# A change to a kernel

A Trainium2 kernel in raw Bass. Each change is traced through the code before it is run; then its result is given, and at the end why.

## The inputs

From the reference program:

~~~python
D_MODEL = 1024
BATCH = 1
SEQ = 256
DEPTH = 2
HEAD_DIM = 64
MEM_HEADS = 4
MEM_WIDTH = MEM_HEADS * HEAD_DIM
SB_HEADS = (D_MODEL - MEM_WIDTH) // (2 * HEAD_DIM)
MOBA_HEADS = SB_HEADS
SB_WIDTH = SB_HEADS * HEAD_DIM
MOBA_WIDTH = MOBA_HEADS * HEAD_DIM
MIX_WIDTH = SB_WIDTH + MOBA_WIDTH + MEM_WIDTH
IN_COLS = 4 * SB_WIDTH + 4 * MOBA_WIDTH + 2 * MEM_WIDTH
MEM_LEN = 256
SB_BLOCK = 128
MOBA_BLOCK = 256
MOBA_TOPK = 3
MOBA_Q_CHUNK = 64
ROPE_THETA = 500000.0
ROPE_DIMS = HEAD_DIM // 4
NORM_EPS = 1e-6
NEG_INF = -1e30
DEPTH_2 = 1
BLOCK = 128
N_META = 16
META_PAD = BLOCK - N_META
WINDOW = 128
ROPE_THETA_2 = 10000.0
RMS_EPS = 1e-6
NEG_INF_2 = -1e30
SWA_Q_HEADS = 16
SWA_KV_HEADS = 4
SWA_GROUP = SWA_Q_HEADS // SWA_KV_HEADS
SWA_WIDTH = SWA_Q_HEADS * HEAD_DIM
DIFF_HEADS = 8
DIFF_V_DIM = 2 * HEAD_DIM
DIFF_WIDTH = DIFF_HEADS * DIFF_V_DIM
D_FF = ((8 * D_MODEL // 3 + 255) // 256) * 256
QA_COLS = SWA_Q_HEADS * HEAD_DIM
KA_COLS = SWA_KV_HEADS * HEAD_DIM
def setup_inputs(seed=0):
    out = dict(first_inputs(seed))
    for name, value in second_inputs(seed + 1).items():
        if name != "x":
            out[name + "_2"] = value
    return out
def setup_inputs(seed=0):
    import zlib
    import numpy as np
    out = dict(_drawn_inputs(seed))
    spreads = {}
    factors = {'norm_g': 3.161,
     'mem_norm_g': 8.0,
     'attn_sink_2': 64.0,
     'diff_subln_gain_2': 3.383,
     'post_mix_gain_2': 3.394,
     'pre_ffn_gain_2': 3.45,
     'post_ffn_gain_2': 16.605}
    for name, (base, spread) in spreads.items():
        noise = np.random.default_rng([zlib.crc32(name.encode()), seed]).standard_normal(out[name].shape)
        drawn = base * np.exp(spread * noise) if base else spread * noise
        out[name] = __import__('jax').numpy.asarray(drawn.astype(out[name].dtype))
    for name, factor in factors.items():
        out[name] = (out[name] * factor).astype(out[name].dtype)
    return out
~~~

## The kernel

This version passes the check below. Parts that the changes do not touch are left out, as marked.

~~~python
import math
from collections import deque
from contextlib import ExitStack
import numpy as np
import concourse.bass as bass
from concourse import mybir
F32 = mybir.dt.float32
F32R = mybir.dt.float32r
BF16 = mybir.dt.bfloat16
ACT = mybir.ActivationFunctionType
ALU = mybir.AluOpType
AX = mybir.AxisListType
P = 128
D = 1024
T = 256
NT = T // P
KC = D // P
DEPTH = 2
DH = 64
MEM_HEADS = 4
MEMW = MEM_HEADS * DH
SBW = (D - MEMW) // 2
ROPE1 = DH // 4
THETA1, THETA2 = 500000.0, 10000.0
EPS = 1e-6
NEG = -1e30
META = 16
QUAD = 32
META_LOAD = (2, 2, 2, -4, 4)
KVH = 4
QA, KA, VA = 1024, 256, 256
QB = KB = VB = 1024
IN2 = QA + KA + VA + QB + KB + VB + 2 * D
DIFF_HEADS = 8
DFF = ((8 * D // 3 + 255) // 256) * 256
LAMBDA_INIT = 0.8 - 0.6 * math.exp(-0.3 * 0)
SCALE = DH ** -0.5
NSLOT = 5
LATE_SLOTS = (5, 6, 7, 8, 9)
NRAW = 4
UK = 2
NSTAGE = 3
NGAIN = 2
SMALL_BANK = 6
SMALL = 6
SPLIT_AHEAD = 3
SPLIT_LAST = ("diff", "mb", "wo", "bswa", "mkv")
C_ID, C_TRI, C_ONE = 0, 128, 256
C_COS1 = 384
C_SIN1 = C_COS1 + NT * ROPE1
C_COS2 = C_SIN1 + NT * ROPE1
C_SIN2 = C_COS2 + NT * DH
C_COSM = C_SIN2 + NT * DH
C_SINM = C_COSM + DH
C_END = C_SINM + DH
B_ID, B_SB, B_LOW, B_UP, B_END = 0, 128, 256, 384, 512
def constant_tables():
    f = np.zeros((P, C_END), np.float32)
    j = np.arange(P)
    f[:, C_ID:C_ID + P] = np.eye(P)
    f[:, C_TRI:C_TRI + P] = -(j[:, None] >= j[None, :]).astype(np.float32)
    def angles(pos, theta, dims):
        inv = np.float32(theta) ** (-np.arange(dims // 2, dtype=np.float32) * np.float32(2.0)
                                    / np.float32(dims))
        a = pos.astype(np.float32)[:, None] * inv.astype(np.float32)[None, :]
        c, s = np.cos(a.astype(np.float64)), np.sin(a.astype(np.float64))
        return np.concatenate([c, c], 1), np.concatenate([-s, s], 1)
    for t in range(NT):
        c, s = angles(t * P + j, THETA1, ROPE1)
        f[:, C_COS1 + t * ROPE1:C_COS1 + (t + 1) * ROPE1] = c
        f[:, C_SIN1 + t * ROPE1:C_SIN1 + (t + 1) * ROPE1] = s
        c, s = angles(META + t * P + j, THETA2, DH)
        f[:, C_COS2 + t * DH:C_COS2 + (t + 1) * DH] = c
        f[:, C_SIN2 + t * DH:C_SIN2 + (t + 1) * DH] = s
    c, s = angles(np.arange(META), THETA2, DH)
    f[:META, C_COSM:C_COSM + DH] = c
    f[:META, C_SINM:C_SINM + DH] = s
    return f
KINDS = {
    "sb": dict(n=512, q=0, k=128, v=256, g=384, heads=2, qw=128),
    "mb": dict(n=512, q=0, k=128, v=256, g=384, heads=2, qw=128),
    "mem": dict(n=512, q=0, g=256, heads=4, qw=256),
    "swa": dict(n=384, q=0, k=256, v=384, heads=4, qw=256),
    "diff": dict(n=384, q=0, k=128, v=256, heads=1, qw=128),
}
class Plan:
    def __init__(self):
        self.groups, self.steps, self.units = [], [], []
        self.bank_user = {}
        self.count = dict.fromkeys(("attn", "evac_act", "evac_dve", "jobs", "softs", "sbs", "outs", "batches",
                                    "his", "gated", "roped", "pts", "blends", "norms", "rstd", "norm_done",
                                    "groups", "silus", "turns", "scales", "tms", "used", "halves"), 0)
    def next(self, name, n=1):
        self.count[name] += n
        return self.count[name]
    def group(self, kind, banks, units, **kw):
        g = dict(kind=kind, banks=banks, t_done=[], free=[], **kw)
        if kind in KINDS:
            g["ga"] = self.next("attn") - 1
            g["by"] = "evac_act"
        elif kind == "mkv":
            g["by"] = "evac_act"
        else:
            g["by"] = None if kind in ("wo2", "fout") else "evac_dve"
        g["prev"] = [self.bank_user.get(b) for b in banks]
        for t, b in enumerate(banks):
            self.bank_user[b] = (g, t)
        g["units"] = [dict(loads=loads, operand=operand, chunks=chunks, g=g, first=(n == 0),
                           last=(n == len(units) - 1))
                      for n, (chunks, loads, operand) in enumerate(units)]
        self.groups.append(g)
        return g
SLOTS = {
    "sb": dict(turn_qk=(0.75,), gate=(1.25, 2.25), scores=(3, 3), later=(4.5, 4.5), out=(7.5, 7.5),
               turn_mix=(8.5,)),
    "mb": dict(turn_mix=(6.5,), turn_qk=(2.5,), gate=(2.25, 4.25), scores=(3, 3), soft=(3.5, 3.5), turn_p=(4.5, 4.5),
               out=(5.5, 5.5)),
    "mem": dict(turn_qk=(1,), gate=(0.25, 2.25), scores=(1.75, 1.75, 4.25, 4.25), soft=(2.25, 2.25, 4.75, 4.75),
                turn_p=(4, 4, 6.5, 6.5),
                out=(5.25, 5.25, 7.5, 7.5), turn_mix=(8.5,)),
    "swa": dict(turn_qk=(3, 3), scores=(4.45, 4.45, 6.45, 6.45), soft=(4.95, 4.95, 6.95, 6.95),
                scale=(5.95, 7.95), turn_p=(6.5, 6.5, 8.5, 8.5), turn_tm=(6.5, 8.5), out_t=(7.5, 9.5),
                mix_t=(7.95, 9.95)),
    "diff": dict(turn_qk=(1.5, 3), scores=(4.25, 4.25), soft=(4.75, 4.75), blend=(6.75,), turn_p=(8.25,), out=(9.5,),
                 turn_mix=(10.75,)),
}
def attention_slots(g):
    slots = {}
    jobs = [dict(g=g, a=a) for a in range(4)]
    for a in (0, 2):
        jobs[a]["mate"] = jobs[a + 1]
    pairs = [dict(g=g, c=n, heads=(jobs[2 * n], jobs[2 * n + 1])) for n in range(2)]
    for what, places in SLOTS[g["kind"]].items():
        for n, at in enumerate(places):
            if what == "turn_qk":
                s = dict(g=g, part=n)
            elif what == "gate":
                s = dict(g=g, t=n)
            elif what == "turn_mix":
                s = dict(g=g)
            elif what in ("scale", "turn_tm", "out_t", "mix_t"):
                s = pairs[n]
            else:
                s = jobs[n]
            slots.setdefault(at, []).append((what, s))
    return slots
def lay_out(timeline):
    due, steps = {}, []
    clock = 0.0
    order = []
    ahead = SPLIT_AHEAD
    free, user = deque(range(NSLOT)), {}
    for what, arg in timeline:
        if what == "more_slots":
            for slot in arg:
                free.appendleft(slot)
        elif what in ("unit", "unit_a") or (what == "flush" and arg and "chunks" in arg):
            slot = free.popleft()
            arg["slot"], arg["before"] = slot, user.get(slot, -1)
            user[slot] = len(order)
            free.append(slot)
            order.append(arg)
    begun = ended = split = 0
    held = len(order)
    def splits(most=len(order)):
        nonlocal split
        while split < min(most, held) and split < begun + ahead and order[split]["before"] < ended:
            steps.append(("split", order[split]))
            split += 1
    def part(name, u):
        nonlocal clock, begun, ended
        g = u["g"]
        tile = 0 if name == "unit" else 1
        if tile == 0:
            assert order[begun] is u
            begun += 1
        steps.append((name, u))
        if name == "unit_end":
            assert order[ended] is u
            ended += 1
        if g["kind"] not in SPLIT_LAST:
            splits()
        if u["last"] and (g["by"] or g["kind"] == "gates"):
            steps.append(("evac", dict(g=g, t=tile)))
            if g["kind"] in ("mb", "swa", "diff") and tile == 1:
                steps.append(("rope", dict(g=g)))
        if u["last"] and g["kind"] in KINDS and name == "unit_end":
            for at, some in attention_slots(g).items():
                due.setdefault(clock + 0.5 + at, []).extend(some)
        clock += 0.5
        for k in sorted(k for k in due if k <= clock):
            steps.extend(due.pop(k))
        if g["kind"] in SPLIT_LAST:
            splits()
    for what, arg in timeline:
        if what == "splits":
            splits(arg)
        elif what == "hold":
            held = len(order) if arg is None else order.index(arg)
        elif what == "ahead":
            ahead = arg
        elif what == "more_slots":
            continue
        elif what == "unit":
            part("unit", arg)
            part("unit_end", arg)
        elif what == "unit_a":
            part("unit", arg)
        elif what == "unit_b":
            part("unit_end", arg)
        elif what == "meta":
            steps.append((what, dict(g=arg, chunks=(0, KC))))
            if not arg.get("evac_later"):
                steps.append(("evac", dict(g=arg, t=0)))
        elif what == "flush":
            rest = [step for k in sorted(due) for step in due.pop(k)]
            assert [step[0] for step in rest].count("turn_mix") <= 1
            for step in rest:
                between = arg is not None and step[0] == "turn_mix"
                for n in range(2):
                    if n:
                        steps.append(step)
                    if between and arg["g"]["kind"] == "metakv":
                        steps.append(("meta", dict(g=arg["g"], chunks=(n * KC // 2, (n + 1) * KC // 2))))
                    elif between:
                        part(("unit", "unit_end")[n], arg)
        else:
            steps.append((what, arg))
    assert not due and begun == ended == split == len(order)
    return steps
def number(pl, steps):
    slot_dmas = [0] * NRAW
    reader = {}
    probs_reader = {}
    outs_of_pt = []
    meta_turned = {}
    x_ready = [(f"s_x{t}", 16) for t in range(NT)]
    xn_ready = {}
    mem_ready = [("s_mem", 16 * NT)] * NT
    ring_free = []
    last_mem = None
    km_ready = 0
    other_ready = {}
    gate_before = {}
    def ring(s, free, of=""):
        n = len(ring_free)
        s[of + "bank"] = SMALL_BANK + n % 2
        s[of + "bank_free"] = ring_free[n - 2] if n >= 2 else None
        ring_free.append(free)
    for what, s in steps:
        g = s.get("g") if isinstance(s, dict) else None
        if what in ("unit", "unit_end"):
            tile = 0 if what == "unit" else 1
            for c in range(*s["chunks"]):
                reader[(s["operand"] if s["operand"] != "f" else "m", c % KC, tile)] = s
            if what == "unit_end":
                s["ended"] = True
            if s["last"]:
                if tile:
                    g["t_done"].append(("unit_used", s["u"] + 1))
                else:
                    g["t_done"].append(("group_done", pl.next("groups")))
        elif what == "split":
            u = len(pl.units)
            s["u"], s["raw"] = u, u % NRAW
            slot_dmas[s["raw"]] += 16 * sum(1 if load[1] == 1 else UK for load in s["loads"])
            s["landed"] = slot_dmas[s["raw"]]
            s["width"] = sum(reps * width for _, reps, _, _, _, _, width in s["loads"])
            pl.units.append(s)
        elif what == "evac":
            t = s["t"]
            g["free"].append(pl.next(g["by"]))
            if g["kind"] == "mkv":
                s["mem_before"] = last_mem
            if g["kind"] == "wo":
                x_ready[t] = ("evac_dve", g["free"][t])
            elif g["kind"] == "metakv":
                meta_kv_ready = g["free"][-1]
            elif g["kind"] == "bdiff":
                xn_ready[(g["n"], t)] = ("evac_dve", g["free"][t])
            elif g["kind"] == "ffn":
                g["silu"] = g.get("silu", []) + [pl.next("silus")]
        elif what == "meta":
            s["jobs"] = pl.count["jobs"]
            if s["chunks"][1] == KC:
                g["t_done"].append(("meta_done", g["n"] + 1))
        elif what == "rope":
            g["roped"] = pl.next("roped")
        elif what == "rope_meta":
            s["roped"] = pl.next("roped")
            s["ready"] = meta_kv_ready
        elif what == "gate":
            s["n"] = pl.next("gated") - 1
            s["before"] = gate_before.get(s["t"])
            gate_before[s["t"]] = s["n"] + 1
        elif what == "scores":
            s["j"] = j = pl.next("jobs") - 1
            s["p_free"] = probs_reader.get(j % 4)
            s["meta_out"] = meta_turned.get(j % 2)
            if g["kind"] == "sb":
                s["sb"] = pl.next("sbs") - 1
            else:
                s["soft"] = pl.next("softs") - 1
            if g["kind"] == "mem":
                g["km_ready"] = km_ready
            g["last_scores"] = j + 1
        elif what == "turn_qk":
            s["batch"] = pl.next("batches") - 1
            s["turned"] = pl.next("turns")
            ring(s, ("turned", s["turned"]))
            g["qk_ready"] = s["turned"]
        elif what == "turn_mk":
            s["batch"] = pl.next("batches") - 1
            s["turned"] = pl.next("turns")
            ring(s, ("turned", s["turned"]))
            km_ready = s["turned"]
            s["mem_before"] = last_mem
        elif what == "blend":
            s["blended"] = pl.next("blends")
            probs_reader[(s["j"] + 1) % 4] = ("blended", s["blended"])
        elif what == "turn_p":
            s["batch"] = pl.next("batches") - 1
            s["pt"] = pl.next("pts") - 1
            ring(s, ("pt_ready", s["pt"] + 1))
            s["pt_free"] = outs_of_pt[s["pt"] - 2] if s["pt"] >= 2 else None
            probs_reader[s["j"] % 4] = ("tp_done", s["batch"] + 1)
            if g["kind"] == "diff":
                meta_turned[s["j"] % 2] = s["pt"] + 1
        elif what == "scale":
# ... lines 330 to 366 left out
        elif what in ("norm", "addnorm", "metanorm"):
# ... lines 368 to 385 left out
            else:
                other_ready[t] = done
        if what in ("turn_norm", "turn_meta", "turn_f", "turn_mix"):
            s["batch"] = pl.next("batches") - 1
            if what != "turn_meta":
# ... lines 391 to 407 left out
def make_plan(W):
    pl = Plan()
    line = []
    def cols(w, rows, *ranges):
        return (w, rows, ranges)
    def add(gi):
        line.extend(("unit", u) for u in gi["units"])
    def units_of(loads_of, operand):
        return [((c, c + UK), loads_of(c), operand) for c in range(0, KC, UK)]
    def norm(what="norm", **kw):
        N = dict(**kw)
        return [(what, dict(norm=N, t=t)) for t in range(1 if what == "metanorm" else NT)]
    def norm_turns(source, dest, t):
        return [("turn_norm", dict(source=source, dest=dest, t=t, c=c)) for c in range(0, KC, 4)]
    def half(N, g, t):
        return ("half", dict(norm=N[0][1]["norm"], g=g, t=t))
    w1 = [W["w_in"][layer] for layer in range(DEPTH)]
    pairs = 0
    def banks():
        nonlocal pairs
        pairs += 1
        return (0, 1) if pairs % 2 else (2, 3)
    def memory_norm():
        return (norm(source="mem", dest="mem_n"),
                [turn for t in range(NT) for turn in norm_turns("mem_n", "m", t)])
    def key_group(layer, where):
        return pl.group("mkv", where, units_of(
            lambda c: [(0, 1, W["w_mem_kv"][layer], c, 0, 0, 2 * MEMW)], "m"), layer=layer)
    def side(gi, extra):
        for n, u in enumerate(gi["units"]):
            line.append(("unit", u))
            line.extend(extra.get(n, []))
    def head_group(layer, kind, p, where=None):
        base = {"sb": 0, "mb": 4 * SBW, "mem": 8 * SBW}[kind]
        if kind == "mem":
            def loads(c):
                return [(0, 1, w1[layer], c, base, 0, 512)]
            mix = [("mix", 6), ("mix", 7)]
        else:
            def loads(c):
                return [(0, 4, w1[layer], c, base + p * P, SBW, P)]
            mix = [("mix", {"sb": 0, "mb": 3}[kind] + p)]
        return pl.group(kind, where or banks(), units_of(loads, "h"), layer=layer, pair=p, mix=mix)
    metas = []
    def meta_group(n):
        c0 = ([QA] + [QA + KA + VA + QB + k * 512 for k in range(4)])[n]
        return pl.group("metakv", ({3: 4}.get(n, 2 + n % 2),), [], n=n, c0=c0)
# ... lines 455 to 527 left out
        def loads(c, kv=kv):
            return [(0, 1, w2, c, kv * 256, 0, 256), (256, 2, w2, c, QA + kv * DH, KA, DH)]
# ... lines 530 to 538 left out
    for d in range(DIFF_HEADS):
        def loads(c, d=d):
            return [(0, 3, w2, c, QA + KA + VA + d * P, QB, P)]
        add(pl.group("diff", (0, 1), units_of(loads, "h"), d=d, mix=[("m", d)]))
    for n in range(2):
        add(pl.group("bswa", (0, 1), units_of(
# ... lines 545 to 580 left out
    def hidden(j, banks):
        return pl.group("ffn", banks, units_of(
            lambda c: [(0, 2, W["w_ffn_in_2"], c, j * 256, DFF, 256)], "h"), j=j)
    f0, f1 = hidden(0, (4, 5)), hidden(1, (0, 1))
    fo = [pl.group("fout", (n, 2 + n), [], n=n) for n in range(2)]
    def outs_of(j):
        return [dict(loads=[(0, 1, W["w_ffn_out_2"], 2 * j, n * 512, 0, 512)],
                     operand="f", chunks=(2 * j, 2 * j + UK), g=fo[n],
                     first=(j == 0), last=(j == nf - 1)) for n in range(2)]
# ... lines 590 to 621 left out
        after = sum(what in ("unit", "unit_a") or (what == "flush" and arg is not None and "chunks" in arg)
                    for what, arg in line[:at])
# ... lines 624 to 629 left out
def build(nc, A, out):
    W = dict(w_in=[A["w_in"][i] for i in range(DEPTH)], w_mem_kv=[A["w_mem_kv"][i] for i in range(DEPTH)],
# ... lines 632 to 635 left out
    U, STEPS = pl.units, pl.steps
    cf_dram = nc.inline_tensor(constant_tables(), name="const_f32").ap()
    ctx = ExitStack()
    with ctx:
        def sb(name, shape, dt=F32):
            return ctx.enter_context(nc.sbuf_tensor(name, shape, dt))
        def sem(name):
            return ctx.enter_context(nc.semaphore(name))
        psum = ctx.enter_context(nc.psum_tensor("psum", [P, 8, 512], F32))
# ... lines 645 to 652 left out
        with ExitStack() as memory:
            m_tiles = [memory.enter_context(nc.sbuf_tensor(name, [P, KC, T], F32R)) for name in ("m_hi", "m_lo")]
# ... lines 655 to 675 left out
        with ExitStack() as attention:
            def early(name, shape):
                return attention.enter_context(nc.sbuf_tensor(name, shape, F32))
# ... lines 679 to 688 left out
        def weights(u):
            if u["slot"] in LATE_SLOTS:
                n = u["slot"] - LATE_SLOTS[0]
                return w_hi2[:, n], w_lo2[:, n]
            return w_hi0[:, u["slot"]], w_lo0[:, u["slot"]]
# ... lines 694 to 701 left out
        SRC = {"x": x, "xn": xn, "mem": mem_v, "mem_n": mem_n}
# ... lines 703 to 725 left out
        negmax = sem("negmax")
        probs_ready = sem("probs_ready")
# ... lines 728 to 756 left out
        SEM = dict(s_x0=s_x[0], s_x1=s_x[1], s_small=s_small, s_meta=s_meta,
# ... lines 758 to 761 left out
        def wait(eng, what):
            if what is not None:
                eng.wait_ge(SEM[what[0]], what[1])
        def rows(w, c):
            return w[c * P:(c + UK) * P, :].rearrange("(k p) n -> p k n", p=P)
# ... lines 767 to 805 left out
        def load_gain(eng, n):
            src, slot = gain_loads[n]
            if n >= NGAIN:
                eng.wait_ge(*gain_freed[n - NGAIN])
            eng.dma_start(gain[:, slot, :], src.partition_broadcast(P).rearrange("p a n -> p (a n)"))\
               .then_inc(s_gain[slot] if n else s_gain_first, 16)
        def bank_free(eng, g, t):
            prev = g["prev"][t]
            if prev is not None and prev[0]["by"]:
                eng.wait_ge(SEM[prev[0]["by"]], prev[0]["free"][prev[1]])
# ... lines 816 to 832 left out
        def mixed_before(ga):
            last = [g["mixed"] for g in by_ga.values() if g["ga"] < ga and g["ga"] % 2 == ga % 2 and "mixed" in g]
            return max(last)
# ... lines 836 to 878 left out
            def link(ins):
                order[0] += 1
                ins.then_inc(pool_order, 1)
                pool.wait_ge(pool_order, order[0])
# ... lines 883 to 984 left out
        def _(pe):
            def spin(times, n):
                for _ in range(times):
                    nc.tensor.matmul(psum[:, 5, 0:n], p_t[:, 0, 0:P], p_t[:, 0, 0:n], start=True, stop=True,
                                     skip_group_check=True)
# ... lines 990 to 992 left out
            def turn(pairs):
                for o, i, n in pairs:
                    last = nc.tensor.transpose(o, i, cf[0:n, C_ID:C_ID + n])
                last.then_inc(tp_done, 1)
            where = {}
            for i, (what, s) in enumerate(STEPS):
# ... lines 999 to 1064 left out
                elif what == "turn_qk":
                    g = s["g"]
                    K = KINDS[g["kind"]]
# ... lines 1068 to 1091 left out
                elif what == "scores" and "mate" in s:
# ... lines 1093 to 1105 left out
                    def mm(o, l, r, start, stop=True):
                        return nc.tensor.matmul(o, l, r, start=start, stop=stop, skip_group_check=True)
                    idb = cb[:, B_ID:B_ID + P]
                    def query(h):
                        lo = 64 * (h["a"] % 2)
                        qoff = (h["a"] // 2) * T if kind in ("swa", "mem") else 0
                        return qk[lo:lo + 64, g["ga"] % 2, qoff:qoff + T]
                    def key(h):
                        lo = 64 * (h["a"] % 2)
                        if kind == "mem":
                            return km_t[lo:lo + 64, h["a"] // 2, :]
                        return qk[lo:lo + 64, g["ga"] % 2, koff:koff + (T + META if kind in ("swa", "diff") else T)]
                    if kind == "sb":
                        for h in pair:
# ... lines 1120 to 1122 left out
                        for h in pair:
                            S = psum[:, 4 + h["j"] % 2]
                            mm(S[:, 0:P], idb, cb[:, B_SB:B_SB + P], False, False)
                            mm(S[:, T:T + P], idb, cb[:, B_SB:B_SB + P], False, True).then_inc(scores_done, 1)
                    elif kind == "mb":
# ... lines 1128 to 1131 left out
                        for h in pair:
                            S = psum[:, 4 + h["j"] % 2]
# ... lines 1134 to 1141 left out
                    else:
                        for t in range(NT):
                            for h in pair:
                                last = mm(psum[:, 2 + 2 * (h["j"] % 2) + t, 0:T + META],
                                          query(h)[:, t * P:(t + 1) * P], key(h), True, kind == "diff")
                                if kind == "diff" and t == NT - 1:
                                    last.then_inc(scores_done, 1)
                        if kind == "swa":
# ... lines 1150 to 1156 left out
                elif what == "later":
                    j = s["j"]
                    pe.wait_ge(sb_soft, s["sb"] + 1)
                    S = psum[:, 4 + j % 2]
# ... lines 1161 to 1163 left out
                    nc.tensor.matmul(S[:, P:T], cf[:, C_ONE:C_ONE + P], r[:, T:384], start=False, stop=True,
                                     skip_group_check=True).then_inc(sb_sum, 1)
                elif what == "turn_p":
                    g = s["g"]
                    kind, j, b = g["kind"], s["j"], s["batch"]
                    wait(pe, s["bank_free"])
                    if kind == "diff":
                        pe.wait_ge(blended, s["blended"])
                    elif kind == "swa":
# ... lines 1173 to 1178 left out
                    todo = [(psum[:, s["bank"], n * P:(n + 1) * P], pr[:, t, k * P:(k + 1) * P], P)
                            for n, (t, k) in enumerate(blocks)]
                    if kind == "diff":
                        todo += [(psum[0:META, 2 + 2 * (j % 2) + t, 384:512], pr[:, t, T:T + META], P)
                                 for t in range(NT)]
# ... lines 1184 to 1207 left out
                elif what == "out":
                    g = s["g"]
                    kind, j, o = g["kind"], s["j"], s["o"]
                    vs = stage[:, g["ga"] % NSTAGE]
                    wide = P if kind == "diff" else DH
                    if kind == "mem":
                        vs, v0 = mkv, MEMW + s["a"] * DH
                    else:
                        v0 = KINDS[kind]["v"] + (s["a"] * DH if kind in ("sb", "mb") else 0)
                    if kind == "diff":
                        vm = gflat[:, META_VB + g["d"] * P:META_VB + (g["d"] + 1) * P]
                    if kind == "sb":
# ... lines 1220 to 1228 left out
                    for t in range(NT):
                        dst = psum[:, s["out_bank"], t * wide:(t + 1) * wide]
                        for n, (blk, kt) in enumerate(blocks[t]):
                            end = n == len(blocks[t]) - 1 and kind != "diff"
                            last = nc.tensor.matmul(dst, src[:, blk * P:(blk + 1) * P], vs[:, kt, v0:v0 + wide],
                                                    start=(n == 0), stop=end)
                        if kind == "diff":
                            last = nc.tensor.matmul(dst, p_tm[:, s["pt"] % 2, t * P:(t + 1) * P], vm,
                                                    start=False, stop=True)
                    last.then_inc(out_done, 1)
                elif what == "turn_mix":
                    g = s["g"]
                    b = s["batch"]
# ... lines 1242 to 1254 left out
        def _(act):
            order = [0]
            def link(ins):
                order[0] += 1
                ins.then_inc(act_order, 1)
                act.wait_ge(act_order, order[0])
            def split(u):
                act.wait_ge(w_landed[u["raw"]], u["landed"])
                if u["before"] >= 0:
                    act.wait_ge(unit_used, u["before"] + 1)
                if u["slot"] in LATE_SLOTS:
                    act.wait_ge(out_done, pl.count["outs"])
                    act.wait_ge(out_used, pl.count["used"])
                    act.wait_ge(roped, pl.count["roped"])
                n = u["width"]
                nc.scalar.activation(weights(u)[0][:, :, 0:n], raw[:, u["raw"], :, 0:n], ACT.Copy)\
                    .then_inc(hi_ready, 1)
            nc.scalar.preload_act_table_set("natural_log_exp_and_others")
            act.wait_ge(eps_set, 1)
            for i, (what, s) in enumerate(STEPS):
# ... lines 1275 to 1289 left out
                elif what in ("norm", "metanorm"):
# ... lines 1291 to 1303 left out
                    nc.scalar.activation(rs, ss, ACT.Exp, scale=-0.5).then_inc(rstd_ready, 1)
                elif what in ("turn_norm", "turn_f", "turn_mix"):
                    b = s["batch"]
                    act.wait_ge(tp_done, b + 1)
# ... lines 1308 to 1310 left out
                elif what == "evac":
# ... lines 1312 to 1316 left out
                    if kind in KINDS:
                        K = KINDS[kind]
# ... lines 1319 to 1360 left out
                elif what in ("scores", "soft"):
                    g = s["g"]
                    kind, j = g["kind"], s["j"]
                    if (kind != "sb") != (what == "soft"):
                        continue
                    wait(act, s["p_free"])
                    if kind == "sb":
                        S = psum[:, 4 + j % 2, 0:384]
# ... lines 1369 to 1373 left out
                    else:
                        act.wait_ge(negmax, s["soft"] + 1)
                        stt = stats[:, j % 4]
                        for t in range(NT):
# ... lines 1378 to 1388 left out
                elif what == "later":
# ... lines 1390 to 1392 left out
                    nc.scalar.activation(pr, psum[:, 4 + j % 2, 0:384], ACT.Exp).then_inc(probs_ready, 1)
                elif what == "turn_p":
                    kind = s["g"]["kind"]
                    act.wait_ge(tp_done, s["batch"] + 1)
# ... lines 1397 to 1399 left out
                    last = nc.scalar.activation(p_t[:, s["pt"] % 2, 0:n], psum[:, s["bank"], 0:n], ACT.Copy)
                    if kind == "diff":
                        b0 = 2 + 2 * (s["j"] % 2)
                        last = nc.scalar.activation(p_tm[0:META, s["pt"] % 2, :].rearrange("p (t q) -> p t q", t=NT),
# ... lines 1404 to 1411 left out
                elif what == "mix_t":
# ... lines 1413 to 1415 left out
                    nc.scalar.activation(S_hi[name][:, c, :], psum[:, s["out_bank"], 0:T], ACT.Copy)\
                        .then_inc(turned_hi, 1)
                elif what == "out" and s["g"]["kind"] == "diff":
                    act.wait_ge(out_done, s["o"] + 1)
                    d = s["g"]["d"]
# ... lines 1421 to 1430 left out
        def _(dve):
            order = [0]
            def link(ins):
                order[0] += 1
                ins.then_inc(dve_order, 1)
                dve.wait_ge(dve_order, order[0])
            def split(u):
                dve.wait_ge(w_landed[u["raw"]], u["landed"])
                dve.wait_ge(hi_ready, u["u"] + 1)
                if u["before"] >= 0:
                    dve.wait_ge(unit_used, u["before"] + 1)
                n = u["width"]
                hi, lo = weights(u)
                nc.vector.tensor_tensor(lo[:, :, 0:n], raw[:, u["raw"], :, 0:n], hi[:, :, 0:n].bitcast(F32),
                                        ALU.subtract)\
                    .then_inc(lo_ready, 1)
            nc.vector.memset(eps_col[:], EPS).then_inc(eps_set, 1)
            nc.vector.memset(p_t[:, 0, :], 0.0).then_inc(warm_zero, 1)
            for i, (what, s) in enumerate(STEPS):
# ... lines 1450 to 1491 left out
                elif what == "turn_meta":
                    dve.wait_ge(tp_done, s["batch"] + 1)
                    dst, src = turn_aps(what, s)
                    nc.vector.tensor_copy(dst[0], src).then_inc(turned, 1)
                elif what in ("turn_norm", "turn_f", "turn_mix"):
                    b = s["batch"]
                    dve.wait_ge(turned_hi, s["hi"])
                    dst, src = turn_aps(what, s)
                    nc.vector.tensor_tensor(dst[1], src, dst[0].bitcast(F32), ALU.subtract).then_inc(turned, 1)
                elif what == "turn_qk":
                    g = s["g"]
                    if g["ga"] >= 2:
                        dve.wait_ge(scores_done, by_ga[g["ga"] - 2]["last_scores"])
                    q_n = NT * P * (KINDS[g["kind"]]["qw"] // P)
                    two = g["kind"] in ("swa", "diff", "mem")
                    dve.wait_ge(tp_done, s["batch"] + 1)
                    n0 = q_n if two else q_n + T
# ... lines 1509 to 1517 left out
                    nc.vector.tensor_copy(km_t[:].rearrange("p c k -> p (c k)"), psum[:, s["bank"], :])\
                        .then_inc(turned, 1)
                elif what == "gate":
# ... lines 1521 to 1526 left out
                    dve.wait_ge(gate_done, s["n"] + 1)
                elif what == "scores":
                    g = s["g"]
                    kind, j = g["kind"], s["j"]
# ... lines 1531 to 1582 left out
                elif what == "mix_t":
                    dve.wait_ge(turned_hi, s["hi"])
                    name, c = s["g"]["mix"][s["c"]]
                    nc.vector.tensor_tensor(S_lo[name][:, c, :], psum[:, s["out_bank"], 0:T],
                                            S_hi[name][:, c, :].bitcast(F32), ALU.subtract).then_inc(turned, 1)
                elif what == "blend":
                    j0 = s["j"]
                    j1 = j0 + 1
# ... lines 1591 to 1680 left out
_INS = ["x", "mem", "norm_g", "w_in", "mem_norm_g", "w_mem_kv", "w_out", "final_norm_g", "meta_tokens_2",
# ... lines 1682 to 1684 left out
def kernel(**inputs):
# ... lines 1686 to 1691 left out
    for name in _INS:
        a = _np.ascontiguousarray(inputs[name])
        arrays[f"in_{name}"] = a
        args[name] = nc.dram_tensor(f"in_{name}", a.shape, _mybir.dt.from_np(a.dtype), kind="ExternalInput").ap()
    out = nc.dram_tensor("out", (1, T, D), F32, kind="ExternalOutput").ap()
# ... lines 1697 to 1700 left out
~~~

## The check

Each version is built for the chip and then run in the instruction-level simulator with its race detector on. The run must end, and the outputs must be finite and agree with the reference within bounds. A version can fail by a data race, a semaphore race, a deadlock, NaN or inf, wrong values, a read of memory that it has not written, or a refusal by the build. The simulator fills memory that was never written with NaN and refuses most reads of bytes that still belong to an earlier tile.

## Change 1, to the kernel above

~~~diff
--- before.py
+++ after.py
@@ -116,12 +116,12 @@
     "mb": dict(turn_mix=(6.5,), turn_qk=(2.5,), gate=(2.25, 4.25), scores=(3, 3), soft=(3.5, 3.5), turn_p=(4.5, 4.5),
                out=(5.5, 5.5)),
     "mem": dict(turn_qk=(1,), gate=(0.25, 2.25), scores=(1.75, 1.75, 4.25, 4.25), soft=(2.25, 2.25, 4.75, 4.75),
-                turn_p=(4, 4, 6.5, 6.5),
-                out=(5.25, 5.25, 7.5, 7.5), turn_mix=(8.5,)),
+                turn_p=(4, 4, 6, 6),
+                out=(5.25, 5.25, 7, 7), turn_mix=(8,)),
     "swa": dict(turn_qk=(3, 3), scores=(4.45, 4.45, 6.45, 6.45), soft=(4.95, 4.95, 6.95, 6.95),
                 scale=(5.95, 7.95), turn_p=(6.5, 6.5, 8.5, 8.5), turn_tm=(6.5, 8.5), out_t=(7.5, 9.5),
                 mix_t=(7.95, 9.95)),
-    "diff": dict(turn_qk=(1.5, 3), scores=(4.25, 4.25), soft=(4.75, 4.75), blend=(6.75,), turn_p=(8.25,), out=(9.5,),
+    "diff": dict(turn_qk=(1.5, 3), scores=(4.25, 4.25), soft=(4.75, 4.75), blend=(6.75,), turn_p=(8.3,), out=(9.5,),
                  turn_mix=(10.75,)),
 }
 def attention_slots(g):
~~~

### Trace

1. The diff, hunk by hunk.
- `SLOTS["mem"]`: `turn_p` for jobs 2 and 3 moves 6.5 → 6, `out` for jobs 2 and 3 moves 7.5 → 7, `turn_mix` moves 8.5 → 8. Touched: step order in `lay_out`, ring banks 6/7, `p_t[pt % 2]`, `tp_done`, `pt_ready`, `out_done`, `probs_ready`.
- `SLOTS["diff"]`: `turn_p` moves 8.25 → 8.3. Touched: the same ring, `p_tm`, and `psum[0:META, 2 + 2 * (j % 2) + t, 384:512]`.
No shape or allocation changes.

2. How a slot becomes a position. At a group's last `unit_end`, with C the clock after `clock += 0.5`, the key is C + at. After each `part`, `sorted(k for k in due if k <= clock)` pops. A group has KC/UK = 4 units, 8 parts, 4.0 of clock. Most semaphore counts come from `number`, which walks the final order, so those follow a reordering.

3. Diff `turn_p`: does the pop time move? Keys C+8.25 and C+8.3 both pop at clock C+8.5. Only the order inside the window (C+8, C+8.5] can change. Equal keys keep insertion order, earlier group first.

4. The neighbours in that window, with diff groups 4.0 apart.
- Group d+1 (C+4): `scores` at 4.25 gives C+8.25; `soft` gives C+8.75; `turn_qk` gives C+5.5 and C+7.
- Group d+2 (C+8): first key C+9.5.
- Group d−1 (C−4): last key 10.75 gives C+6.75.
Before: key C+8.25 holds `turn_p(d)`, then `scores(d+1)` twice. After: `scores(d+1)` twice, then `turn_p(d)` at C+8.3. The order flips for d = 0..6, provided consecutive diff groups are 4.0 apart, as the printed `for d in range(DIFF_HEADS)` loop gives. For d = 7 no diff scores follow.

5. Banks after the flip. Each diff group has two score jobs, j0 and j0+1. They write `psum[:, 2 + 2 * (h["j"] % 2) + t, 0:T + META]`, banks 2–5, columns 0:272. `turn_p(d)` uses jobs[0], and its transposes write `psum[0:META, 2 + 2 * (j % 2) + t, 384:512]`. Group d+1 starts at j0+2, with the same parity. With j0 even, both use banks 2 and 3, and partitions 0:16 lie in quadrant 0. The columns are disjoint, but the Trainium skill, page "PSUM — Partial Sum Buffer", states that two engines on one bank × quadrant collide even on disjoint columns.

6. New PE order: `scores(d+1)` matmuls with `scores_done`, then parts or none, then the `turn_p(d)` transposes. Both pop in the same window, so they are adjacent. The DVE max step for group d+1 belongs to `scores` or `soft` (branch head `elif what == "scores"`, body left out). It reads the score banks and feeds `negmax`; ACT then does `act.wait_ge(negmax, s["soft"] + 1)` and exponentiates from the same banks. Does PE's `turn_p(d)` wait for those readers? Its printed waits are `bank_free`, which names the ring bank's user two places back, and `blended` of group d (slot 6.75). Neither comes after the DVE read of group d+1's scores. Lines 1173–1178 are left out, following `elif kind == "swa":`. So the PE transposes into banks 2/3 and the DVE read released by `scores_done` are unordered on the printed lines.

7. The guard that used to hold. `s["meta_out"] = meta_turned.get(j % 2)`, with `meta_turned[s["j"] % 2] = s["pt"] + 1` set at `turn_p`. Before, `scores(d+1)` took the `pt` of group d and so could wait for ACT's copy into `p_tm`. After the flip it takes the `pt` of group d−1 (None for d = 0), and the guard lags one group. ACT's copy out of the bank also follows `tp_done`, with no printed wait for the DVE reads: a second unordered pair.

8. `p_free`. `probs_reader[j % 4]` is set at `turn_p`. Group d uses j0, j0+1 and group d+1 uses j0+2, j0+3, distinct mod 4. `scores(d+2)` at C+12.25 comes after `turn_p(d)`. This closes. No wait cycle is visible, since the stale `meta_out` is only weaker.

9. Mem group. Own order: `soft` 4.75, `out` 5.25, `turn_p` 6, `out` 7, `turn_mix` 8, which keeps producer before consumer. `outs_of_pt[pt - 2]` for jobs 2 and 3 needs the outs of jobs 0 and 1 at 5.25, already numbered. The interleaving with neighbouring groups is built in lines 455–527, left out; a following `flush` pops in sorted order. The printed lines show no fault here.

10. Weighing. The mem shift keeps its own order. The diff shift puts PE's META transposes after the next group's scores in the same banks, with no printed wait against the DVE and ACT readers, from d = 0 onward. Since columns are disjoint, values could survive, so the first failure expected is the PSUM bank conflict reported as a data race.

Verdict before the run: it fails with a data race (chance of passing: 17 in 100).

### Result

The version failed with a data race.

~~~text
PsumBankConflict: PSUM bank conflict (core 0): DVE READ(psum) and the earlier PE WRITE(psum) both use PSUM bank 2, partitions 0-31, and nothing orders them: the earlier instruction is PE instruction #2098 and engine DVE is only synchronized with PE instructions through #2092.
Prior Instruction I-4267 :  PE Matmult out=[dt.float32@psum_set+1408:[[4096, 16], [1, 128]]] in=[dt.float32@cf_set:[[832, 128], [1, 128]], dt.float32@probs_set+256:[[2176, 128], [1, 16]]] start_tensor_calc=True stop_tensor_calc=True is_transpose=True tile_size=(128, 32) tile_position=(0, 0) 
Current Instruction I-10349 : DVE TensorReduce wait:S[probs_ready]>=47 out=[dt.float32@stats_set+16:[[32, 128], [1, 2]]] in=[dt.float32@psum_set+1024:[[4096, 128], [512, 2], [1, 272]]] op=AluOpType.max axis=AxisListType.X negate=True  update:S[negmax]++1
~~~

## Trying a fix

Step 6 found this. PE #2098 is the META transpose at column 384 of bank 2; DVE's max over 0:272 feeds `negmax`, and DVE knows PE only through #2092. Keeping 8.3 requires PE to wait for `negmax` through every score job already numbered.

~~~diff
--- before.py
+++ after.py
@@ -327,4 +327,5 @@
             if g["kind"] == "diff":
                 meta_turned[s["j"] % 2] = s["pt"] + 1
+                s["maxed"] = pl.count["softs"]
         elif what == "scale":
             s["scaled"] = pl.next("scales")
@@ -1170,4 +1171,5 @@
                     if kind == "diff":
                         pe.wait_ge(blended, s["blended"])
+                        pe.wait_ge(negmax, s["maxed"])
                     elif kind == "swa":
                         pe.wait_ge(scaled, s["scaled"])
~~~

The reduction itself increments `negmax`, so the transposes follow the DVE read, and ACT's META copy follows them through `tp_done`. ACT's later exponentials stay behind that copy in its own queue. The counted score steps precede `turn_p`, so no cycle is seen. Left-out DVE waits, score columns read after a transpose in the same bank, and the moved mem slots remain risks; passing is more likely than not. Chance of passing: 72 in 100.

The patched version passed the check.

The pass confirms the added order for the simulator; the patched version was not run on a chip. It cures the fault and keeps both moves, giving up the overlap of these transposes with the next group's maxes. It waits slightly beyond need: the odd job's max reads banks 4 and 5. "Every score job already numbered" is too wide: `softs` leaves out `sb` jobs. Nor is this wait required to keep 8.3: a diff `scores` key strictly between 4.3 and 4.5 would put `turn_p` before the next group's scores again. That alternative was not run.

## Why change 1 failed

The rule is per bank × quadrant, not per address: the checker enforces it, as its message shows, and the Trainium skill, "PSUM — Partial Sum Buffer", states that two engines there at the same time collide even on disjoint columns. Before the change, the tie at 8.25 kept insertion order, so `turn_p` came before the next group's scores and its transposes preceded the matmul that DVE waits for. A chip could be harmed when the two overlap: status 1004, and mostly wrong data in the colliding read, in a share that depends on the footprint.

The trace in hindsight. Steps 4 to 6 decided it and hold. The even j0 of step 5 and the DVE reader of step 6 were assumptions, which the message confirms. Step 7's pair of ACT's META copy and the DVE max was not reported; the patched version orders it through `negmax` and then `tp_done`. Step 10 goes too far in naming ACT readers: ACT's `soft` at 8.75 follows its own `turn_p`, which waits for `tp_done`. Step 9 rested on left-out lines; the patched version keeps the mem shift, which settles it for the simulator.

To carry over. When a schedule key moves, even by a fraction, list the keys of neighbouring groups that it tied with or crosses. For each flipped pair, check what both touch, PSUM by bank × quadrant and SBUF by bytes, whether a wait still orders the two, and whether a guard computed in step order now names an older step.
